# A change to a kernel

A Trainium2 kernel in raw Bass. Each change is traced through the code before it is run; then its result is given, and at the end why.

## The inputs

From the reference program:

~~~python
D_MODEL = 1024
BATCH = 1
SEQ = 256
DEPTH = 2
N_EVEN = (DEPTH + 1) // 2
N_ODD = DEPTH // 2
NORM_EPS = 1e-6
HG_DK = 128
HG_HEADS = D_MODEL // HG_DK
HG_WIDTH = HG_HEADS * HG_DK
HG_CHUNK = 64
SSM_HEADDIM = 64
SSM_HEADS = D_MODEL // SSM_HEADDIM
SSM_WIDTH = SSM_HEADS * SSM_HEADDIM
SSM_GROUPS = 2
SSM_STATE = 128
SSM_CONV = 4
SSM_CHUNK = 64
SSM_XBC = SSM_WIDTH + 2 * SSM_GROUPS * SSM_STATE
IN_SIZES = (HG_WIDTH, HG_WIDTH, HG_WIDTH, HG_WIDTH, SSM_WIDTH, SSM_XBC, SSM_HEADS)
IN_COLS = 4 * HG_WIDTH + SSM_WIDTH + SSM_XBC + SSM_HEADS
MIX_WIDTH = HG_WIDTH + SSM_WIDTH
RW_HEADSIZE = 64
RW_HEADS = D_MODEL // RW_HEADSIZE
RW_DECAY_LORA = 64
RW_AAA_LORA = 64
RW_GATE_LORA = 128
RW_GN_EPS = 64e-5
N_EXPERTS = 16
N_EXPERT_GROUPS = 4
EXPERTS_PER_GROUP = N_EXPERTS // N_EXPERT_GROUPS
TOP_K = 2
D_EXPERT = D_MODEL // 2
kernel_name = "hybrid_hgrn2_ssd_rwkv7_grouped_moe"
~~~

The reference program's inputs, by name, type and shape:

~~~text
x: float32 [1, 256, 1024]
c: float32 [1, 1024]
mod_w: float32 [2, 1024, 6144]
mod_b: float32 [2, 6144]
norm_w: float32 [2, 2, 1024]
hg_lb_logits: float32 [3, 1024]
ev_w_in: float32 [1, 1024, 6672]
ev_hg_norm: float32 [1, 1024]
ev_conv_w: float32 [1, 4, 1536]
ev_conv_b: float32 [1, 1536]
ev_dt_bias: float32 [1, 16]
ev_a_log: float32 [1, 16]
ev_d_skip: float32 [1, 16]
ev_ssm_norm: float32 [1, 1024]
ev_w_out: float32 [1, 2048, 1024]
od_mu: float32 [1, 6, 1024]
od_w_rkv: float32 [1, 3, 1024, 1024]
od_w_dec0: float32 [1, 1024]
od_w_dec1: float32 [1, 1024, 64]
od_w_dec2: float32 [1, 64, 1024]
od_a0: float32 [1, 1024]
od_a1: float32 [1, 1024, 64]
od_a2: float32 [1, 64, 1024]
od_g1: float32 [1, 1024, 128]
od_g2: float32 [1, 128, 1024]
od_k_k: float32 [1, 1024]
od_k_a: float32 [1, 1024]
od_r_k: float32 [1, 16, 64]
od_ln_w: float32 [1, 1024]
od_ln_b: float32 [1, 1024]
od_w_o: float32 [1, 1024, 1024]
router_w: float32 [1024, 16]
router_b: float32 [16]
moe_w1: float32 [2, 16, 1024, 512]
moe_w3: float32 [2, 16, 1024, 512]
moe_w2: float32 [2, 16, 512, 1024]
final_norm_w: float32 [1024]
~~~

## The kernel

This version passes the check below. Parts that the changes do not touch are left out, as marked.

~~~python
from contextlib import ExitStack
import concourse.bass as bass
from concourse import mybir
F32 = mybir.dt.float32
I32 = mybir.dt.int32
ALU = mybir.AluOpType
ACT = mybir.ActivationFunctionType
AX = mybir.AxisListType
P = 128
D = 1024
S = 256
KB = D // P
NT = S // P
# ... lines 14 to 16 left out
HEAD = 64
NH = D // HEAD
# ... lines 19 to 36 left out
def layout_vectors():
# ... lines 38 to 44 left out
    at = {}
    for g, rows in enumerate(groups):
        r = 0
        for name, n in rows:
# ... lines 49 to 64 left out
def trunk(nc, t, out):
    tiles = weight_tiles()
# ... lines 67 to 70 left out
    for stage in tiles:
        rows = []
        for n, tile in enumerate(stage):
            slot = n % SLOTS
            landed[slot] += n_dma.get(tile[0], 1)
            rows.append((tile, slot, landed[slot]))
        plan.append(rows)
        moe_base.append(list(landed))
        landed = [x + NE // 2 - (slot in BORROWED) for slot, x in enumerate(landed)]
    places = {(s, kind): [n for n, row in enumerate(rows) if row[0][0] == kind]
              for s, rows in enumerate(plan) for kind in {row[0][0] for row in rows}}
# ... lines 82 to 84 left out
    with ExitStack() as ctx:
# ... lines 86 to 90 left out
        bank = [ctx.enter_context(nc.psum_tensor(f"bank{i}", [P, W], F32)) for i in range(8)]
# ... lines 92 to 106 left out
        ident = sb("ident", [P, P])
# ... lines 108 to 238 left out
        sc_full = sem("sc_full")
        score_taken = sem("score_taken")
        cross_taken = sem("cross_taken")
# ... lines 242 to 247 left out
        w_full = sem("w_full")
        w_ready = sem("w_ready")
        u_full = sem("u_full")
        u_ready = sem("u_ready")
# ... lines 252 to 291 left out
        vN1 = buf(7).rearrange("p (t h n) -> p t h n", t=NT, h=NH)
        sgT = blocks(10)
        cum = arena[:, 12 * BUF:12 * BUF + KB * (S + 1)].rearrange("p (k s) -> p k s", k=KB)
        AR = buf(1, 2).rearrange("p (k t a s) -> p k t a s", k=KB, t=NT, a=2)
        rwB, rwK = by_tile(8), by_tile(6)
        oR = AR[:, :, :, 0, :]
        lora = [scratch[:, i * S:(i + 1) * S] for i in range(3)]
        bvN = buf(5).rearrange("p (t h n) -> p t h n", t=NT, h=NH)
        rinv = [arena[:, 12 * BUF + KB * (S + 1) + i * 2 * S:12 * BUF + KB * (S + 1) + (i + 1) * 2 * S]
                for i in range(2)]
        LT = weight(2).rearrange("p (u s) -> p u s", u=4 * KB)
        XT = weight(3).rearrange("p (u s) -> p u s", u=4 * KB)
        X = buf(11).rearrange("p (u s) -> p u s", u=4 * KB)
        diag = buf(7)[:, 0:1024].rearrange("p (u s) -> p u s", u=4 * KB)
        xt32 = arena[:, 12 * BUF + KB * (S + 1):12 * BUF + KB * (S + 1) + 1024].rearrange("p (u s) -> p u s", u=4 * KB)
        inner_tmp = scratch[:, 0:S]
        inner_flat = scratch[:, 3 * S:7 * S]
        inner = inner_flat.rearrange("p (s t) -> p s t", s=32)
        pslot = [weight(slot) for slot in (4, 5, 0, 1)]
        def part(pr, off, n):
# ... lines 312 to 319 stand in the diff
            return part(pr, 22, 1)
        def tm6(pr):
            return part(pr, 23, 2)
        def wv(pr, tt):
            return part(pr, 25 + tt, 1)
        def uneg(pr, tt):
# ... lines 326 to 331 stand in the diff
        VAR_BANK = (2, 3, 3, 3)
        BV_BANK = (0, 1, 6, 7)
        hN = buf(2).rearrange("p (t d) -> p t d", t=NT)
        m3 = buf(3)
        pick = m3[:, 0:2 * P].rearrange("p (t c) -> p t c", t=NT)
        pick2 = m3[:, 2 * P:4 * P].rearrange("p (t c) -> p t c", t=NT)
        spread = m3[:, 4 * P:6 * P]
        spread2 = m3[:, 6 * P:8 * P]
        hid = m3[:, 8 * P:12 * P]
        hsil = m3[:, 12 * P:16 * P]
        ymoe = buf(4)[:, 0:D]
        rows4 = buf(4)[:, D:D + 4 * S].rearrange("p (r s) -> p r s", r=4)
        hgT = buf(6)[:, 0:KB * P].rearrange("p (k c) -> p k c", k=KB)
        hidT = buf(6)[:, KB * P:KB * P + FB * P].rearrange("p (f c) -> p f c", f=FB)
        rt = buf(5)
        logit_const = scratch[:, 2 * S:2 * S + NE]
        rstd_cols = scratch[:, 2 * S + NE:2 * S + NE + NT]
        before = scratch[:, 2 * S + 32:2 * S + 48].rearrange("p (j i) -> p j i", j=4)
# ... lines 350 to 365 left out
        def _(sp):
            def load(tile, slot):
                kind, l, j = tile
                if kind == "mod":
                    srcs = [(w_cols(slot), row_block(t["mod_w"][l])[:, :, j * W:(j + 1) * W])]
                elif kind == "in":
                    srcs = [(w_cols(slot), row_block(t["ev_w_in"][0])[:, :, j * W:(j + 1) * W])]
                elif kind == "out":
                    srcs = [(w_rows(slot), row_block(t["ev_w_out"][0])[:, 4 * j:4 * j + 4, :])]
                elif kind == "rkv":
                    srcs = [(w_cols(slot), row_block(t["od_w_rkv"][0, l])[:, :, j * W:(j + 1) * W])]
                elif kind == "wo":
                    srcs = [(w_rows(slot), row_block(t["od_w_o"][0])[:, 4 * j:4 * j + 4, :])]
                elif kind == "la":
# ... lines 380 to 383 left out
                elif kind == "lb":
# ... lines 385 to 389 left out
            def load_small():
                sp.dma_start(dt_bias[:], t["ev_dt_bias"].rearrange("a h -> h a")).then_inc(small_landed, 16)
                sp.dma_start(a_log[:], t["ev_a_log"].rearrange("a h -> h a")).then_inc(small_landed, 16)
                skip = t["ev_d_skip"].rearrange("a (j two) -> two (a j)", two=2)
                for hh in range(2):
                    sp.dma_start(dskip[hh * HEAD:(hh + 1) * HEAD, :],
                                  skip[hh:hh + 1, :].to_broadcast([HEAD, KB])).then_inc(small_landed, 16)
# ... lines 397 to 400 left out
            def wait_used(l, n):
                kind, l_mod, j = plan[l][n][0]
                at = places[l, kind].index(n)
                if kind == "mod":
                    sp.wait_ge(mod_full, 12 * l_mod + j + 1)
                elif kind == "in":
                    sp.wait_ge(proj_full, 2 * at + 2)
                elif kind in ("out", "wo"):
                    sp.wait_ge(tile_used, (USED[0] if l else 0) + at + 1)
                elif kind == "la":
                    sp.wait_ge(lora_full, 3)
                elif kind == "lb":
                    sp.wait_ge(proj_full, FULL_LORA)
                elif kind == "rkv":
                    sp.wait_ge(proj_full, FULL_LORA + 2 * at + 2)
            for l in range((NSUB + 1) // 2):
                base = M[l]
                for n, (tile, slot, _) in enumerate(plan[l]):
# ... lines 419 to 422 left out
                    elif l == 0 and n == 2:
                        sp.wait_ge(vec_landed, 16 * (len(VEC) - COND))
                    elif l > 0 and n == 0:
                        g_end = sp.value_load(tab_i[0:1, NE:NE + 1], min_val=NE // 2, max_val=NE)
                        sp.wait_ge(M[l - 1]["w1_done"], g_end)
                    elif l > 0 and n == 2:
                        sp.wait_ge(M[l - 1]["w3_done"], g_end)
                    elif l > 0 and n == 4:
# ... lines 431 to 438 left out
                def expert(pair, place, slot, signal):
                    kind, e = place // 2, place % 2
                    sp.dma_start((w_rows if kind == 2 else w_cols)(slot),
                                 row_block(t[names[kind]][l, 2 * pair + e])).then_inc(signal, 16)
# ... lines 443 to 445 left out
                for i, slot in enumerate([x for x in order if last[x] < first_out]):
                    wait_used(l, last[slot])
                    if l:
                        sp.wait_ge(ry_full, 5 + i)
                        if i == 2:
                            sp.wait_ge(u_ready, 16)
# ... lines 452 to 481 left out
                with sp.Fori(3, NE // 2) as i:
                    done = sp.value_load(tab_i[0:1, bass.ds(i + NE // 2, 1)], min_val=1, max_val=NE)
                    for slot in range(SLOTS):
                        kind, e = slot // 2, slot % 2
                        if kind == 0 and e == 0:
                            sp.wait_ge(base["w1_done"], done)
                        elif kind == 1 and e == 0:
                            sp.wait_ge(base["w3_done"], done)
                        elif kind == 2 and e == 0:
                            sp.wait_ge(base["down_half"], done * 2)
                        sp.dma_start((w_rows if kind == 2 else w_cols)(slot), views[kind][:, bass.ds(2 * i + e, 1)]
# ... lines 493 to 498 left out
        def _(pool):
# ... lines 500 to 504 left out
            link(pool.memset(ident[:], 0.0))
            link(pool.affine_select(out=ident[:], in_=ident[:], compare_op=ALU.not_equal, fill=1.0, base=0,
# ... lines 507 to 510 left out
            for hh in range(2):
                link(pool.memset(halves[hh * HEAD:(hh + 1) * HEAD, hh:hh + 1], 1.0))
            for strip in range(4):
                fs = slice(32 * strip, 32 * (strip + 1))
                link(pool.tensor_copy(strip_sum[fs, :], ident[fs, 32 * strip:32 * strip + NE]))
            link(pool.memset(same_head[:], 0.0))
            for hh in range(2):
                fs = slice(hh * HEAD, (hh + 1) * HEAD)
                link(pool.memset(same_head[fs, fs], 1.0))
# ... lines 520 to 538 left out
            link(pool.tensor_tensor(strict[:], causal[:], ident[:], ALU.subtract))
            inner = [ident[:]] + [tri[:, i, :] for i in range(6)]
# ... lines 541 to 545 left out
            for i, h in enumerate(HALVES + [P]):
                e = buf(eT[i % 2]).rearrange("p (b two h) -> p b two h", two=2, h=h)
                b = buf(5).rearrange("p (b two h) -> p b two h", two=2, h=h)
                kv = buf(4).rearrange("p (b two h) -> p b two h", two=2, h=h)
# ... lines 550 to 566 left out
            pool.wait_ge(proj_full, FULL_LORA + 4)
            pool.memset(weight(3), 0.0)
            pool.wait_ge(a_ready, 4)
            for tt in range(NT):
                mid = cum[:, :, tt * P + MID:tt * P + MID + 1].to_broadcast([P, KB, P])
                ins = pool.tensor_tensor(by_tile(10)[:, :, tt, :], cum[:, :, 1 + tt * P:1 + (tt + 1) * P], mid,
                                         ALU.subtract)
            ins.then_inc(rw_diff, 1)
            pool.memset(buf(11), 0.0)
            pool.wait_ge(rw_exp, 4)
            pool.wait_ge(proj_evac, 26 + 12 + 8)
            pool.tensor_tensor(AR[:, :, :, 1, :], by_tile(5), by_tile(10), ALU.mult).then_inc(r_ready, 1)
            pool.wait_ge(keys_ready, 2)
            for pr in range(KB):
                if pr == 1:
                    pool.wait_ge(r_ready, 1)
                    pool.tensor_tensor(by_tile(10), AR[:, :, :, 1, :], rwK, ALU.mult).then_inc(r_ready, 1)
                if pr < 4:
                    pool.wait_ge(proj_full, FULL_LORA + 6 + 2 * pr)
                else:
                    pool.wait_ge(sc_full, 6 * (pr - 4) + 6)
                for which, keys in ((0, rwK), (1, rwB)):
                    ins = pool.tensor_scalar(kcross(pr, which), keys[:, pr, 0, :], kmid[:, pr:pr + 1], None, ALU.mult)
                ins.then_inc(kc_ready, 1)
            expert_norm(3)
        @block.tensor
        def _(pe):
            pe.wait_ge(basics, 1)
            def norm(k, after_sums=None):
                parts, total = norm_banks(k)
                if k == 0:
                    pe.wait_ge(vec_cols, 1)
                for b in range(KB):
                    pe.wait_ge(sq_ready, 4 * k + b // 2 + 1)
                    strip = b % 4
                    mm = pe.matmul(parts[32 * strip:32 * (strip + 1), :], ones[:, 0:32], squares[:, b, :],
                                   start=(b < 4), stop=(b >= 4))
                mm.then_inc(parts_full, 1)
# ... lines 605 to 648 left out
            def modulation(m, row_bank):
# ... lines 650 to 653 left out
                for r in range(2):
                    for c in range(4):
                        k = 4 * r + c
                        mm = pe.matmul(row_bank[32 * c:32 * (c + 1), :], slide[g][:, k, 31 - i:63 - i],
                                       w_cols(slot)[:, k, :], start=(m == a and r == 0), stop=(m == b - 1 and r == 1),
                                       skip_group_check=True)
# ... lines 660 to 667 left out
            def out_projection(stage, first, n, srcs, ready):
                for j in range(n):
                    ready(j)
                    _, slot = take(stage, first + j)
                    for d in range(KB):
                        for kk in range(4):
                            mm = pe.matmul(bank[d // 2][:, (d % 2) * S:(d % 2 + 1) * S],
                                           w_rows(slot)[:, kk, d * P:(d + 1) * P], srcs(4 * j + kk),
                                           start=(j == 0 and kk == 0 and d % 2 == 0),
                                           stop=(j == n - 1 and kk == 3), skip_group_check=True)
                    mm.then_inc(tile_used, 1)
            pe.wait_ge(cond_landed, 16 * COND)
            pe.transpose(bank[4][:, P:2 * P], vrows[:, 1, :], ident[:]).then_inc(vec_T, 1)
            pe.wait_ge(x_landed, 16)
            for k in range(KB):
                for tt in range(NT):
                    mm = pe.transpose(bank[k // 2][:, (k % 2) * S + tt * P:(k % 2) * S + (tt + 1) * P],
                                      xN[:, tt, k * P:(k + 1) * P], ident[:])
# ... lines 686 to 688 left out
            for g in (0, 2):
                mm = pe.transpose(bank[5][:, g * P:(g + 1) * P], vrows[:, g, :], ident[:])
# ... lines 691 to 705 left out
            def diagonal():
                pe.wait_ge(proj_evac, 8)
                pe.wait_ge(k_ready, 1)
                for r in range(2):
                    for tt in range(NT):
                        ps = score_bank()
                        for h in range(4):
                            ss = slice(tt * P, (tt + 1) * P)
# ... lines 714 to 716 left out
            def level_scores(i):
# ... lines 718 to 721 left out
                if h < P:
                    for tt in range(NT):
                        ps = score_bank()
                        for hh in range(KB):
                            et = e[:, hh, tt * P:(tt + 1) * P]
                            right = et.rearrange("p (b two h) -> p b two h", two=2, h=h)[:, :, 1, :]
# ... lines 728 to 739 left out
            for n in range(13):
# ... lines 741 to 747 left out
                elif MOD_FIRST + n == 12:
# ... lines 749 to 761 left out
            for u in range(4):
                if u >= 2:
                    pe.wait_ge(o_evac, u - 1)
                elif u == 0:
                    pe.wait_ge(dtz, 1)
                for c in range(2):
                    h = 2 * u + c
                    hs = slice(h * P, (h + 1) * P)
# ... lines 770 to 776 left out
            for a in range(2):
                for tt in range(NT):
                    mm = pe.transpose(bank[4][:, (2 * a + tt) * NH:(2 * a + tt + 1) * NH],
                                      dts[:, 3 + a, tt * P:(tt + 1) * P], ident[0:NH, 0:NH])
# ... lines 781 to 783 left out
            for u in range(4):
# ... lines 785 to 788 left out
                for c in range(4):
                    mm = pe.transpose(ps[:, c * P:(c + 1) * P],
                                      xpad[:, 4 * half + c, TAPS - 1 + tt * P:TAPS - 1 + (tt + 1) * P], ident[:])
# ... lines 792 to 811 left out
            def decay_row(h):
                if h >= 2:
                    pe.wait_ge(dec_diff, h - 1)
                pe.matmul(bank[4 + h % 2][:, 0:S], ident[0:NH, h:h + 1].to_broadcast([NH, P]), dts[:, 4, :],
                          start=True, stop=True).then_inc(row_full, 1)
            def head_out(h):
# ... lines 818 to 821 left out
                o = bank[6 + pr % 2][c * HEAD:(c + 1) * HEAD, :]
                m = dec[:, h % NDEC, :]
                hs = slice(h * HEAD, (h + 1) * HEAD)
                pe.matmul(o[:, 0:S], xdt[:, 0, hs], m[:, 0:S], start=True, stop=True)
                pe.matmul(o[:, P:S], xdt[:, 1, hs], m[:, S:S + P], start=False, stop=True,
                          skip_group_check=True).then_inc(y_full, 1)
# ... lines 828 to 844 left out
            def moe(l, k):
# ... lines 846 to 849 left out
                pe.matmul(bank[4][:, 0:NE], ident[:], router_b[:], start=False, stop=True).then_inc(m["const_full"], 1)
                def logits(first, last):
                    for kk in range(first, last):
                        for tt in range(NT):
                            pe.matmul(bank[5][:, tt * NE:(tt + 1) * NE], xT[:, kk, tt * P:(tt + 1) * P],
                                      router_w[:, kk, NE:2 * NE], start=(kk == 0 and tt == 0), stop=(kk == KB - 1),
                                      skip_group_check=True)
# ... lines 857 to 859 left out
                for tt in range(NT):
                    mm = pe.matmul(bank[5][:, 2 * NE + tt:2 * NE + tt + 1], norm_rstd[:, tt * P:(tt + 1) * P],
                                   ident[:, 0:1], start=False, stop=True, skip_group_check=True)
# ... lines 863 to 871 left out
                def scatter(half, first=False, last=False):
                    for d in range(4 * half, 4 * half + 4):
                        mm = pe.matmul(bank[d // 2][:, (d % 2) * S:(d % 2 + 1) * S], ymoe[:, d * P:(d + 1) * P],
                                       spread, start=(first and d % 2 == 0), stop=last, skip_group_check=True)
# ... lines 876 to 884 left out
                pe.matmul(bank[5][:, 0:2 * NE], strict[:], sel, start=True, stop=False, skip_group_check=True)
                pe.matmul(bank[5][:, 2 * NE:3 * NE], ones[:, 0:P], sel[:, NE:2 * NE], start=False, stop=False,
                          skip_group_check=True)
                pe.matmul(bank[5][:, NE:3 * NE], ones[:, 0:P], sel[:, 0:NE].unsqueeze(1).to_broadcast([P, 2, NE]),
                          start=False, stop=True, skip_group_check=True).then_inc(m["rank_full"], 1)
                pe.wait_ge(m["const_evac"], l + 1)
                for u in range(4):
# ... lines 892 to 894 left out
                    for c in range(4):
                        pe.wait_ge(h_ready, 4 * k + (4 * half + c) // 2 + 1)
                        mm = pe.transpose(bank[HN_BANK[u]][:, c * P:(c + 1) * P],
                                          hT[:, 4 * half + c, tt * P:(tt + 1) * P], ident[:])
                    mm.then_inc(m["hN_full"], 1)
                pe.wait_ge(m["hN_evac"], 4 * l + 4)
                for half in range(2):
                    pe.wait_ge(m["slots_ready"], 2 * l + half + 1)
                    for i in range(2):
                        for tt in range(NT):
                            r = 2 * (1 - half) + i
                            mm = pe.matmul(bank[4 + half][:, i * S + tt * P:i * S + (tt + 1) * P],
                                           tok4[:, tt, r:r + 1].to_broadcast([P, P]), ident[:], start=True, stop=True)
# ... lines 908 to 913 left out
                def block_of_slots(g, slots, landed_wait):
# ... lines 915 to 933 left out
                    for f in range(FB):
                        mm = pe.transpose(bank[4][:, f * P:(f + 1) * P], hid[:, f * P:(f + 1) * P], ident[:])
# ... lines 936 to 950 left out
                for pair in range(2):
                    n = pe.value_load(tab_i[0:1, pair:pair + 1], min_val=1, max_val=4)
                    g0 = pe.value_load(tab_i[0:1, NE // 2 + pair:NE // 2 + pair + 1], min_val=0, max_val=NE)
                    def landed_wait(place, pair=pair):
                        if pair and place in BORROWED:
                            pe.wait_ge(ahead_landed, 16 * len(BORROWED) * (l + 1))
                        else:
                            pe.wait_ge(tile_landed[place], (lo[place] + pair + 1) * 16)
                    with pe.Fori(0, n) as j:
                        block_of_slots(g0 + j, tuple(SLOTS + x if x in BORROWED else x for x in ring_slots) if pair
# ... lines 961 to 975 left out
            if NSUB >= 3:
# ... lines 977 to 1011 left out
                def key_products(j):
# ... lines 1013 to 1015 left out
                    for pr in (2 * j, 2 * j + 1):
                        for tt in range(NT):
                            for hh in range(2):
                                fs = slice(hh * HEAD, (hh + 1) * HEAD)
                                v = (2 * (pr % 2) + tt) * P
                                mm = pe.matmul(bank[4 + 2 * (j % 2) + hh][:, v:v + P], rwB[fs, pr, tt, :],
                                               AR[fs, pr, tt, 0, :], start=True, stop=True)
# ... lines 1023 to 1034 left out
                        project_T(slot, mixed[(3 + n) % 2], between=between)
                pe.wait_ge(mix_ready, 7)
                rkv(0, 0)
                rkv(0, 1, early_lengths)
                pe.wait_ge(mix_ready, 8)
                rkv(1, 0, late_lengths)
                pe.wait_ge(kk_max, 4)
                for j in range(4):
                    key_products(j)
                rkv(1, 1)
                pe.wait_ge(mix_ready, 9)
                rkv(2, 0)
                rkv(2, 1)
                def score_fill(pr, f):
                    n = 3 * pr + f
                    if f == 2:
# ... lines 1051 to 1059 stand in the diff
                            ps = bank[fill_banks(n)[hh]]
# ... lines 1061 to 1072 stand in the diff
                def t5(pr):
                    if pr >= 2:
                        pe.wait_ge(inv_ready, solved(pr - 2, 1))
                    ps = bank[2 + pr % 2]
                    for u in range(4):
                        U = 4 * pr + u
                        for b in (0, 2):
                            mm = pe.matmul(ps[q32[b + 1], 32 * u:32 * (u + 1)], LT[q32[b], U, q32[b + 1]],
                                           X[q32[b], U, 0:32], start=True, stop=True)
                    mm.then_inc(mid_full, 1)
                def x5(pr):
                    pe.wait_ge(mid_ready, solved(pr, 0))
                    ps = bank[2 + pr % 2]
                    for u in range(4):
                        U = 4 * pr + u
                        us = slice(P + 32 * u, P + 32 * (u + 1))
# ... lines 1089 to 1093 left out
                def t6(pr):
                    pe.wait_ge(inv_ready, solved(pr, 0))
                    for u in range(4):
                        U = 4 * pr + u
                        mm = pe.matmul(bank[2 + pr % 2][MID:P, 2 * P + MID * u:2 * P + MID * (u + 1)],
                                       LT[0:MID, U, MID:P], X[0:MID, U, :], start=True, stop=True)
                    mm.then_inc(mid_full, 1)
                def x6(pr):
                    pe.wait_ge(mid_ready, solved(pr, 1))
                    for u in range(4):
                        U = 4 * pr + u
                        mm = pe.matmul(bank[2 + pr % 2][0:MID, 2 * P + MID * u:2 * P + MID * (u + 1)],
                                       tm6(pr)[MID:P, MID * u:MID * (u + 1)], XT[MID:P, U, MID:P],
                                       start=True, stop=True)
                    mm.then_inc(inv_full, 1)
# ... lines 1109 to 1132 stand in the diff
                                       start=True, stop=True)
                    mm.then_inc(u_full, 1)
                def outputs(pr):
                    def step(cols, keys, scores, first, last):
                        for hh in range(2):
                            o = bank[4 + pr % 2][hh * HEAD:(hh + 1) * HEAD, 2 * P:4 * P]
                            mm = pe.matmul(o[:, cols], keys(hh), scores(hh), start=first, stop=last)
                        return mm
                    pe.wait_ge(u_ready, solved(pr, 1))
                    pe.wait_ge(score_taken, 4 * pr + 4)
                    v = lambda tt: lambda hh: vN1[:, tt, 2 * pr + hh, :]
                    un = lambda tt: lambda hh: uneg(pr, tt)[:, hh * HEAD:(hh + 1) * HEAD]
                    one, two = slice(0, P), slice(P, S)
                    step(one, v(0), lambda hh: sc(pr, 1, 0, hh), True, False)
# ... lines 1147 to 1154 stand in the diff
                        mm = pe.matmul(bank[MEAN_BANK[u]][:, c * S:(c + 1) * S], same_head[:], oR[:, 2 * u + c, :, :],
                                       start=True, stop=True)
                    mm.then_inc(mean_full, 1)
                def head_var(u):
                    pe.wait_ge(squares_ready, 2 + u)
                    for c in range(2):
                        mm = pe.matmul(bank[VAR_BANK[u]][:, c * S:(c + 1) * S], same_head[:],
                                       blocks(3)[:, 2 * u + c, :], start=True, stop=True)
                    mm.then_inc(var_full, 1)
                def bonus_columns(half):
                    for pr in range(4 * half, 4 * half + 4):
                        for tt in range(NT):
                            mm = pe.transpose(bank[BV_BANK[pr // 2]][:, (pr % 2) * S + tt * P:(pr % 2) * S + (tt + 1) * P],
                                              bvN[:, tt, 2 * pr:2 * pr + 2, :].rearrange("p h n -> p (h n)"), ident[:])
                    mm.then_inc(bvT_full, 1)
                pe.wait_ge(inverted, 3)
                pe.wait_ge(proj_evac, FULL_LORA + 12)
                pe.wait_ge(lt_evac, 4)
                pe.wait_ge(r_ready, 1)
                pe.wait_ge(keys_ready, 2)
                for jj in range(-1, KB // 2 - 1):
                    now = (2 * jj, 2 * jj + 1) if jj >= 0 else ()
                    a, b = 2 * jj + 2, 2 * jj + 3
                    for pr in now:
                        solve_w(pr, 0)
                    t5(a)
                    t5(b)
                    score_fill(a, 0)
                    for pr in now:
                        solve_u(pr, 0)
# ... lines 1185 to 1200 stand in the diff
                    score_fill(b, 2)
                a, b = KB - 2, KB - 1
# ... lines 1203 to 1215 stand in the diff
                pe.wait_ge(score_taken, 4 * KB)
                bonus_columns(0)
                solve_u(a, 1)
                solve_u(b, 1)
                head_var(0)
                head_var(1)
                outputs(a)
                outputs(b)
                pe.wait_ge(ry_ready, 6)
                pe.wait_ge(stat_ln, 10)
                head_mean(2)
                bonus_columns(1)
                pe.wait_ge(stat_ln, 11)
                head_var(2)
                pe.wait_ge(ry_ready, 8)
# ... lines 1231 to 1239 left out
            for u in range(8):
                q, tt = u // 2, u % 2
                pe.wait_ge(h_ready, 4 * NSUB + q + 1)
                for c in range(2):
                    mm = pe.transpose(bank[u][:, c * P:(c + 1) * P],
                                      hT[:, 2 * q + c, tt * P:(tt + 1) * P], ident[:])
                mm.then_inc(o_full, 1)
        @block.scalar
        def _(act):
# ... lines 1249 to 1267 left out
            def mod_evac(g, row_bank):
                act.wait_ge(mod_full, MOD_GROUPS[g][1])
                act.activation(mod_rows[g], row_bank[:], ACT.Copy).then_inc(mod_row, 1)
            def norm_root(k, meanwhile=None):
                act.preload_act_table_set("natural_log_exp_and_others")
                parts, total = norm_banks(k)
                for u in range(4):
                    if k == 0:
# ... lines 1276 to 1278 left out
                        act.activation(flat(xT), bank[u][:], ACT.Copy).then_inc(xT_evac, 1)
# ... lines 1280 to 1286 left out
                act.activation(norm_parts, parts, ACT.Copy).then_inc(parts_evac, 1)
# ... lines 1288 to 1318 left out
            def evacuate(dst, func=ACT.Copy, **kw):
# ... lines 1320 to 1323 left out
            def evac_T(dst, first, func=ACT.Copy):
# ... lines 1325 to 1344 left out
            def evac_xbc(first):
                for u in range(2):
# ... lines 1347 to 1350 left out
                    act.activation(xpad[:, b:b + 2, TAPS - 1:],
                                   bank[n % 4][:].rearrange("p (k s) -> p k s", k=2), ACT.Copy).then_inc(proj_evac, 1)
# ... lines 1353 to 1379 left out
            for u in range(4):
                act.wait_ge(o_full, u + 1)
                dst = lambda x: x[:, 2 * u:2 * u + 2, :].rearrange("p k s -> p (k s)")
                act.activation(dst(oa), bank[6 + u % 2][:], ACT.Copy)
# ... lines 1384 to 1401 left out
            def moe(l, k):
                m = M[l]
                def take_const():
                    act.wait_ge(m["const_full"], l + 1)
                    act.activation(logit_const, bank[4][:, 0:NE], ACT.Copy).then_inc(m["const_evac"], 1)
# ... lines 1407 to 1418 left out
                for u in range(4):
                    half, tt = u // 2, u % 2
                    act.wait_ge(m["hN_full"], 4 * l + u + 1)
                    act.activation(hN[:, tt, half * W:(half + 1) * W], bank[HN_BANK[u]][:], ACT.Copy).then_inc(m["hN_evac"], 1)
                for half in range(2):
                    act.wait_ge(m["slot_full"], 2 * l + half + 1)
                    r = 2 * (1 - half)
                    ins = act.activation(rows4[:, r:r + 2, :].rearrange("p r s -> p (r s)"),
                                         bank[4 + half][:], ACT.Copy)
                ins.then_inc(m["rows_ready"], 1)
                def take_a():
                    act.activation(hgT[:, 0:4, :].rearrange("p k c -> p (k c)"), bank[6][:],
                                   ACT.Copy).then_inc(m["hga_ready"], 1)
# ... lines 1432 to 1435 left out
                with act.Fori(0, total) as g:
# ... lines 1437 to 1441 left out
                    act.activation(hidT[:, :, :].rearrange("p f c -> p (f c)"), bank[4][:],
                                   ACT.Copy).then_inc(m["hidT_ready"], 1)
                    act.wait_ge(m["down_half"], g * 2 + 1)
                    act.wait_ge(m["scat_done"], g + 2)
                    act.activation(ymoe[:, 0:W], bank[5][:], ACT.Copy).then_inc(m["y0_ready"], 1)
            if NSUB >= 2:
                moe(0, 1)
            if NSUB >= 3:
                norm(2)
                lora_func = [ACT.Tanh, ACT.Copy, ACT.Sigmoid]
                for i, (dst, bias) in enumerate(((sgT, "od_w_dec0"), (aT, "od_a0"), (ggT, None))):
# ... lines 1453 to 1455 left out
                    for u in range(4):
                        n = evac[0]
                        act.wait_ge(proj_full, n + 1)
                        if bias is None:
                            ins = act.activation(dst[:, 2 * u:2 * u + 2, :].rearrange("p k s -> p (k s)"),
                                                 bank[n % 4][:], ACT.Copy)
# ... lines 1462 to 1475 left out
                def evac_keys(u):
                    n = evac[0]
                    act.wait_ge(proj_full, n + 1)
                    act.activation(k1T[:, 2 * u:2 * u + 2, :].rearrange("p k s -> p (k s)"), bank[n % 4][:], ACT.Copy)
                    if u == 0:
                        act.wait_ge(keys_ready, 1)
                    for c in range(2):
                        b = 2 * u + c
                        act.activation(kkT[:, b, :], bank[n % 4][:, c * S:(c + 1) * S], ACT.Copy,
# ... lines 1485 to 1493 left out
                def evac_products(j):
                    act.wait_ge(lt_full, j + 1)
                    for hh in range(2):
                        dst = LT[:, 8 * j:8 * j + 8, :].rearrange("p (v h) s -> p v h s", h=2)[:, :, hh, :]
                        ins = act.activation(dst, bank[4 + 2 * (j % 2) + hh][:].rearrange("p (v s) -> p v s", v=4),
                                             ACT.Copy, scale=-1.0)
                    ins.then_inc(lt_evac, 1)
                def evac_values(j):
                    for tt in range(NT):
                        evacuate(vN1[:, tt, 8 * j:8 * j + 8, :].rearrange("p h n -> p (h n)"))
# ... lines 1504 to 1521 left out
                act.wait_ge(inverted, 2)
                for b in range(4):
                    fs = slice(32 * b, 32 * (b + 1))
                    ins = act.activation(XT[fs, :, fs], xt32[fs], ACT.Copy)
                ins.then_inc(xt_ready, 1)
                act.wait_ge(inverted, 3)
                act.activation(X[32:64, :, 32:64], X[32:64, :, 0:32], ACT.Copy).then_inc(xt_ready, 1)
                evac_values(1)
                def middle5(pr):
                    act.wait_ge(mid_full, solved(pr, 0))
                    for fs in (slice(32, 64), slice(96, P)):
                        ins = act.activation(tm5(pr)[fs, :], bank[2 + pr % 2][fs, 0:P], ACT.Copy)
                    ins.then_inc(mid_ready, 1)
                def middle6(pr):
                    act.wait_ge(mid_full, solved(pr, 1))
                    act.activation(tm6(pr)[MID:P, :], bank[2 + pr % 2][MID:P, 2 * P:4 * P],
# ... lines 1538 to 1551 stand in the diff
                                   scale=-1.0).then_inc(u_ready, 1)
                def deviation(u):
                    act.wait_ge(mean_used, u + 1)
                    act.activation(by_tile(3)[:, 2 * u:2 * u + 2, :, :], oR[:, 2 * u:2 * u + 2, :, :],
                                   ACT.Square).then_inc(squares_ready, 1)
                def head_root(u):
                    act.wait_ge(var_full, u + 1)
                    logarithm(pairs_of(3)[u], bank[VAR_BANK[u]][:], 1.0 / HEAD, eps_col[:, 1:2])
                    inverse_roots([pairs_of(3)[u]], 9 + u)
# ... lines 1561 to 1578 stand in the diff
                head_root(2)
                deviation(3)
                head_root(3)
            if NSUB >= 4:
                moe(1, 3)
            norm(NSUB)
            for u in range(8):
                q, tt = u // 2, u % 2
                act.wait_ge(o_full, 4 + u + 1)
                act.activation(hN[:, tt, 2 * q * P:(2 * q + 2) * P], bank[u][:, 0:S],
                               ACT.Copy).then_inc(o_evac, 1)
        @block.vector
        def _(dve):
            count = [0]
            def link(ins):
                count[0] += 1
# ... lines 1595 to 1665 left out
            def level_diff(i):
                h = (HALVES + [P])[i]
                e = buf(eT[i % 2]).rearrange("p (b two h) -> p b two h", two=2, h=h)
                b = buf(5).rearrange("p (b two h) -> p b two h", two=2, h=h)
# ... lines 1670 to 1673 left out
            def level_mult(i):
                h = (HALVES + [P])[i]
                e = buf(eT[i % 2]).rearrange("p (b two h) -> p b two h", two=2, h=h)
                q = buf(2).rearrange("p (b two h) -> p b two h", two=2, h=h)
# ... lines 1678 to 1680 left out
            def level_take(i):
                h = HALVES[i]
                for tt in range(NT):
# ... lines 1684 to 1686 left out
                    dst = scd[:, tt, :, :].rearrange("p u (b two h) -> p u b two h", two=2, h=h)[:, :, :, 1, :]
                    mk = level[:, i, :].rearrange("p (b two h) -> p b two h", two=2, h=h)[:, :, 1, :]
# ... lines 1689 to 1693 left out
            for r in range(2):
                for tt in range(NT):
                    m = 2 * r + tt
                    dve.wait_ge(score_full, m + 1)
                    tt_(scd[:, tt, 4 * r:4 * r + 4, :], bank[4 + m % 2][:].rearrange("p (u s) -> p u s", u=4),
                        ident[:].unsqueeze(1).to_broadcast([P, 4, P]), ALU.mult).then_inc(score_evac, 1)
# ... lines 1700 to 1738 left out
            for u in range(4):
                tt, half = u // 2, u % 2
                dve.wait_ge(xs_full, u + 1)
                tt_(xdt[:, tt, half * W:(half + 1) * W].rearrange("p (h n) -> p h n", n=HEAD),
                    bank[[5, 6, 7, 5][u]][:].rearrange("p (h n) -> p h n", n=HEAD),
                    dtN[:, 0, tt, 8 * half:8 * half + 8].unsqueeze(2).to_broadcast([P, 8, HEAD]),
# ... lines 1745 to 1807 left out
            def moe(l, k):
# ... lines 1809 to 1817 left out
                for where, low in ((slice(0, 2 * NE), -0.6), (slice(2 * NE, 3 * NE), -0.05)):
# ... lines 1819 to 1920 left out
            if NSUB >= 3:
# ... lines 1922 to 1971 left out
                def key_scale(u):
                    v = slice(2 * u * S, (2 * u + 2) * S)
# ... lines 1974 to 1977 left out
                def key_first(u):
                    tt_(AR[:, 2 * u:2 * u + 2, :, 0, :], by_tile(11)[:, 2 * u:2 * u + 2, :, :],
# ... lines 1980 to 1998 left out
                quad = [slice(32 * b, 32 * (b + 1)) for b in range(4)]
                for j in range(4):
                    dve.wait_ge(lt_evac, j + 1)
                    us = slice(8 * j, 8 * j + 8)
# ... lines 2003 to 2018 left out
                def two(mask):
                    return mask[:].unsqueeze(1).to_broadcast([P, 2, P])
                def by_head(pr, off, hh):
                    return part(pr, off, 4).rearrange("p (t h s) -> p t h s", t=2, h=2)[:, :, hh, :]
                def take_keys(pr):
                    for hh in range(2):
                        n = 3 * pr
                        dve.wait_ge(sc_full, 2 * n + hh + 1)
                        ps = bank[fill_banks(n)[hh]][:].rearrange("p (t a s) -> p t a s", t=2, a=2)
                        tt_(by_head(pr, 0, hh), ps[:, :, 0, :], two(strict), ALU.mult)
                        tt_(by_head(pr, 4, hh), ps[:, :, 1, :], two(causal), ALU.mult).then_inc(score_taken, 1)
                def take_b(pr):
                    for hh in range(2):
                        n = 3 * pr + 1
                        dve.wait_ge(sc_full, 2 * n + hh + 1)
                        ps = bank[fill_banks(n)[hh]][:, 0:2 * P].rearrange("p (t s) -> p t s", t=2)
                        tt_(by_head(pr, 8, hh), ps, two(causal), ALU.mult).then_inc(score_taken, 1)
                def take_x5(pr):
                    dve.wait_ge(inv_full, solved(pr, 0))
                    us = slice(4 * pr, 4 * pr + 4)
# ... lines 2039 to 2044 left out
                def take_x6(pr):
                    dve.wait_ge(inv_full, solved(pr, 1))
# ... lines 2047 to 2054 left out
                def take_mean(u):
# ... lines 2056 to 2058 left out
                    stt(v, four(bank[MEAN_BANK[u]][:]), -1.0 / HEAD, v, ALU.mult, ALU.add).then_inc(mean_used, 1)
# ... lines 2060 to 2075 left out
                tt_(bvN, vN1, beta[:].rearrange("p (t h) -> p t h", t=NT).unsqueeze(3).to_broadcast(
                    [P, NT, NH, HEAD]), ALU.mult).then_inc(bv_ready, 1)
# ... lines 2078 to 2085 left out
                for half in range(2):
# ... lines 2087 to 2097 left out
                    v = slice(half * 4 * S, (half + 1) * 4 * S)
# ... lines 2099 to 2109 left out
def kernel(**inputs):
# ... lines 2111 to 2115 left out
    for name in INPUTS:
        a = np.ascontiguousarray(inputs[name])
        arrays[f"in_{name}"] = a
        args[name] = nc.dram_tensor(f"in_{name}", a.shape, mybir.dt.from_np(a.dtype), kind="ExternalInput").ap()
    out = nc.dram_tensor("out_0", (1, S, D), F32, kind="ExternalOutput").ap()
# ... lines 2121 to 2123 left out
~~~

## The check

Each version is built for the chip and then run in the instruction-level simulator with its race detector on. The run must end, and the outputs must be finite and agree with the reference within bounds. A version can fail by a data race, a semaphore race, a deadlock, NaN or inf, wrong values, a read of memory that it has not written, or a refusal by the build. The simulator fills memory that was never written with NaN and refuses most reads of bytes that still belong to an earlier tile. The race detector takes semaphore waits and drains, with what follows from them, as order. Queue order serves between TensorE's matmuls and transposes, except in the row-tile case below; on another engine it does not order a compute instruction's write after an earlier compute instruction's read, whatever the distance. It also counts as data races, when nothing orders them, two engines on one PSUM bank and 32-partition quadrant, reads included; two matmuls from different row tiles of one tiling mode into one bank and quadrant; and two Pool instructions in which different Q7 cores both read or both write the same 16 partitions, the cores being counted from each operand's start partition. A wait on an engine's compute instruction covers its earlier compute instructions. Most reads of SBUF or PSUM bytes last written under another tensor's name are refused, padding included.

## Change 1, to the kernel above

~~~diff
--- before.py
+++ after.py
@@ -312,8 +312,10 @@
             return pslot[pr % 4][:, off * P:(off + n) * P]
         def sc(pr, kind, tt, hh):
             return part(pr, kind * 4 + tt * 2 + hh, 1)
-        def scro(pr, kind, hh):
-            return part(pr, 12 + kind * 2 + hh, 1)
+        def keyT(pr, which):
+            return part(pr, 12 + which, 1)
+        def state(pr):
+            return part(pr, 14, 1)[:, 0:HEAD]
         def kcross(pr, which):
             return part(pr, 20 + which, 1)
         def tm5(pr):
@@ -326,6 +328,8 @@
             return part(pr, 27 + tt, 1)
         def solved(pr, step):
             return 4 * (pr // 2) + 2 * step + pr % 2 + 1
+        def stepped(pr, step):
+            return 6 * (pr // 2) + 2 * step + pr % 2 + 1
         def fill_banks(n):
             return (6, 7) if n % 2 else (0, 1)
         MEAN_BANK = (2, 3, 2, 2)
@@ -1051,9 +1055,14 @@
                         pe.wait_ge(score_taken, 4 * pr + 2)
                         pe.wait_ge(kc_ready, pr + 1)
                     elif pr and f:
-                        pe.wait_ge(cross_taken, 2 * pr)
+                        pe.wait_ge(cross_taken, pr)
                     elif pr:
                         pe.wait_ge(score_taken, 4 * pr)
+                    if f == 2:
+                        for which in range(2):
+                            pe.transpose(bank[fill_banks(n)[0]][:, which * P:(which + 1) * P], kcross(pr, which),
+                                         ident[:]).then_inc(sc_full, 1)
+                        return
                     for half in range(2):
                         for hh in range(2):
                             fs = slice(hh * HEAD, (hh + 1) * HEAD)
@@ -1061,12 +1070,9 @@
                             if f == 0:
                                 mm = pe.matmul(ps[:, half * S:(half + 1) * S], rwK[fs, pr, half, :],
                                                AR[fs, pr, half, :, :], start=True, stop=True)
-                            elif f == 1:
+                            else:
                                 mm = pe.matmul(ps[:, half * P:(half + 1) * P], rwB[fs, pr, half, :],
                                                AR[fs, pr, half, 1, :], start=True, stop=True)
-                            else:
-                                mm = pe.matmul(ps[:, half * S:(half + 1) * S], kcross(pr, half)[fs, :],
-                                               AR[fs, pr, 1, :, :], start=True, stop=True)
                             if half:
                                 mm.then_inc(sc_full, 1)
                 q32 = [slice(32 * b, 32 * (b + 1)) for b in range(4)]
@@ -1109,24 +1115,33 @@
                 def solve_w(pr, tt):
                     bw = bank[4 + pr % 2]
                     if tt:
-                        pe.wait_ge(u_ready, solved(pr, 0))
-                        pe.wait_ge(cross_taken, 2 * pr + 2)
+                        pe.wait_ge(w_ready, stepped(pr, 1))
                     else:
                         pe.wait_ge(score_taken, 4 * pr + 2)
                         if pr >= 2:
                             pe.wait_ge(ry_ready, pr - 1)
                     for hh in range(2):
-                        o = bw[:, hh * HEAD:(hh + 1) * HEAD]
-                        h = 2 * pr + hh
-                        mm = pe.matmul(o, sc(pr, 0, tt, hh), vN1[:, tt, h, :], start=True, stop=(tt == 0))
-                        if tt:
-                            pe.matmul(o, scro(pr, 0, hh), vN1[:, 0, h, :], start=False, stop=False)
-                            mm = pe.matmul(o, scro(pr, 2, hh), uneg(pr, 0)[:, hh * HEAD:(hh + 1) * HEAD],
-                                           start=False, stop=True)
+                        mm = pe.matmul(bw[:, hh * HEAD:(hh + 1) * HEAD], sc(pr, 0, tt, hh), vN1[:, tt, 2 * pr + hh, :],
+                                       start=(hh == 0), stop=(tt == 0), skip_group_check=True)
+                    if tt:
+                        for hh in range(2):
+                            fs = slice(hh * HEAD, (hh + 1) * HEAD)
+                            mm = pe.matmul(bw[:, fs], AR[fs, pr, 1, 0, :], state(pr)[fs, :], start=False, stop=True,
+                                           skip_group_check=True)
+                    mm.then_inc(w_full, 1)
+                def solve_state(pr):
+                    pe.wait_ge(cross_taken, pr + 1)
+                    pe.wait_ge(u_ready, solved(pr, 0))
+                    for which in range(2):
+                        for hh in range(2):
+                            fs = slice(hh * HEAD, (hh + 1) * HEAD)
+                            mm = pe.matmul(bank[4 + pr % 2][fs, 0:HEAD], keyT(pr, which)[:, fs],
+                                           uneg(pr, 0)[:, fs] if which else vN1[:, 0, 2 * pr + hh, :],
+                                           start=(which == 0), stop=(which == 1))
                     mm.then_inc(w_full, 1)
                 def solve_u(pr, tt):
                     pe.wait_ge(inv_ready, solved(pr, 1))
-                    pe.wait_ge(w_ready, solved(pr, tt))
+                    pe.wait_ge(w_ready, stepped(pr, 2 * tt))
                     for hh in range(2):
                         mm = pe.matmul(bank[4 + pr % 2][:, P + hh * HEAD:P + (hh + 1) * HEAD],
                                        XT[:, 4 * pr + 2 * tt + hh, :], wv(pr, tt)[:, hh * HEAD:(hh + 1) * HEAD],
@@ -1147,8 +1162,8 @@
                     step(one, un(0), lambda hh: sc(pr, 2, 0, hh), False, True)
                     step(two, v(1), lambda hh: sc(pr, 1, 1, hh), True, False)
                     step(two, un(1), lambda hh: sc(pr, 2, 1, hh), False, False)
-                    step(two, v(0), lambda hh: scro(pr, 1, hh), False, False)
-                    mm = step(two, un(0), lambda hh: scro(pr, 3, hh), False, True)
+                    rows = lambda hh: slice(hh * HEAD, (hh + 1) * HEAD)
+                    mm = step(two, lambda hh: state(pr)[rows(hh), :], lambda hh: AR[rows(hh), pr, 1, 1, :], False, True)
                     mm.then_inc(ry_full, 1)
                 def head_mean(u):
                     for c in range(2):
@@ -1185,16 +1200,18 @@
                     x5(a)
                     x5(b)
                     score_fill(a, 1)
+                    for pr in now:
+                        solve_state(pr)
                     score_fill(a, 2)
+                    t6(a)
+                    t6(b)
                     for pr in now:
                         solve_w(pr, 1)
-                    t6(a)
-                    t6(b)
                     score_fill(b, 0)
+                    x6(a)
+                    x6(b)
                     for pr in now:
                         solve_u(pr, 1)
-                    x6(a)
-                    x6(b)
                     score_fill(b, 1)
                     for pr in now:
                         outputs(pr)
@@ -1203,13 +1220,15 @@
                 solve_w(a, 0)
                 solve_w(b, 0)
                 pe.wait_ge(r_ready, 2)
-                pe.wait_ge(cross_taken, 2 * KB)
+                pe.wait_ge(cross_taken, KB)
                 head_sums(bank[6], by_tile(10)).then_inc(bonus_full, 1)
                 solve_u(a, 0)
                 solve_u(b, 0)
                 pe.wait_ge(ry_ready, 4)
                 head_mean(0)
                 head_mean(1)
+                solve_state(a)
+                solve_state(b)
                 solve_w(a, 1)
                 solve_w(b, 1)
                 pe.wait_ge(bv_ready, 1)
@@ -1538,14 +1557,14 @@
                                    ACT.Copy).then_inc(mid_ready, 1)
                 def cross_copy(pr):
                     n = 3 * pr + 2
-                    for hh in range(2):
-                        act.wait_ge(sc_full, 2 * n + hh + 1)
-                        act.activation(part(pr, 12, 8).rearrange("p (q h s) -> p q h s", q=4, h=2)[:, :, hh, :],
-                                       bank[fill_banks(n)[hh]][:].rearrange("p (q s) -> p q s", q=4),
-                                       ACT.Copy).then_inc(cross_taken, 1)
+                    act.wait_ge(sc_full, 2 * n + 2)
+                    act.activation(part(pr, 12, 2), bank[fill_banks(n)[0]][:, 0:2 * P], ACT.Copy).then_inc(cross_taken, 1)
                 def take_w(pr, tt):
-                    act.wait_ge(w_full, solved(pr, tt))
+                    act.wait_ge(w_full, stepped(pr, 2 * tt))
                     act.activation(wv(pr, tt), bank[4 + pr % 2][:, 0:P], ACT.Copy).then_inc(w_ready, 1)
+                def take_state(pr):
+                    act.wait_ge(w_full, stepped(pr, 1))
+                    act.activation(state(pr), bank[4 + pr % 2][:, 0:HEAD], ACT.Copy).then_inc(w_ready, 1)
                 def take_u(pr, tt):
                     act.wait_ge(u_full, solved(pr, tt))
                     act.activation(uneg(pr, tt), bank[4 + pr % 2][:, P:2 * P], ACT.Copy,
@@ -1561,18 +1580,27 @@
                 for jj in range(-1, KB // 2):
                     now = (2 * jj, 2 * jj + 1) if jj >= 0 else ()
                     ahead = (2 * jj + 2, 2 * jj + 3) if jj < KB // 2 - 1 else ()
-                    for tt in range(NT):
-                        for pr in now:
-                            take_w(pr, tt)
-                        for pr in ahead:
-                            (middle6 if tt else middle5)(pr)
-                        if tt and not ahead:
-                            deviation(0)
-                            deviation(1)
-                        for pr in now:
-                            take_u(pr, tt)
-                        for pr in ahead[tt:tt + 1]:
-                            cross_copy(pr)
+                    for pr in now:
+                        take_w(pr, 0)
+                    for pr in ahead:
+                        middle5(pr)
+                    for pr in now:
+                        take_u(pr, 0)
+                    for pr in now:
+                        take_state(pr)
+                    for pr in ahead[0:1]:
+                        cross_copy(pr)
+                    for pr in ahead:
+                        middle6(pr)
+                    for pr in now:
+                        take_w(pr, 1)
+                    if not ahead:
+                        deviation(0)
+                        deviation(1)
+                    for pr in now:
+                        take_u(pr, 1)
+                    for pr in ahead[1:2]:
+                        cross_copy(pr)
                 head_root(0)
                 head_root(1)
                 deviation(2)
~~~

### Trace

1. The hunks in order.
- Names: `scro` (parts 12..19) gives way to `keyT` (parts 12, 13) and `state` (part 14, 64 columns).
- `stepped(pr, step)`: three counts per `pr` for `w_full` and `w_ready`.
- `score_fill`: `cross_taken` wait becomes `pr`; `f == 2` becomes two transposes of `kcross` into `bank[fill_banks(n)[0]]`, one `sc_full` increment each.
- The old cross matmuls are removed.
- `solve_w`: new waits, `start=(hh == 0)`, and for `tt == 1` two K=64 matmuls into `bw[:, fs]`. New `solve_state` into `bank[4 + pr % 2][fs, 0:HEAD]`. `solve_u` waits `stepped`.
- `outputs`: last step uses `state` and `AR[..., 1, 1, :]`.
- The TensorE loop is reordered, with `solve_state` added there and in the tail, and `cross_taken` waited to `KB` in the tail.
- ScalarE: `cross_copy` is one copy, `take_w` recounted, `take_state` new, the loop reordered.

2. Do the `w_full` and `w_ready` counts match? For the pair (0, 1), TensorE issues `solve_w(0,0)`, `solve_w(1,0)`, `solve_state(0)`, `solve_state(1)`, `solve_w(0,1)`, `solve_w(1,1)`, giving 1..6. `stepped(0,0)=1`, `stepped(1,0)=2`, `stepped(0,1)=3`, `stepped(1,1)=4`, `stepped(0,2)=5`, `stepped(1,2)=6`. ScalarE issues `take_w(·,0)`, `take_state`, `take_w(·,1)` in the same order. Pair (2, 3) gives 7..12 and pair (6, 7) gives 19..24; the tail keeps the same order. Each semaphore has one incrementing engine among the printed lines. The counts agree.

3. `sc_full` and `cross_taken`. `sc_full` still gains two per fill, six per `pr`. `cross_copy(0)` waits `2*2+2 = 6`, the second transpose. `cross_taken` gains one per `pr`, ending at 8 = `KB`. `score_fill(1,1)` has n=4, banks (0,1); bank 0 was filled by `score_fill(0,2)` (n=2) and read by `cross_copy(0)`, so the wait `cross_taken >= 1` covers it. Bank 1 was last read by `take_keys(0)`, covered by the earlier `score_taken >= 2` in `score_fill(0,2)`. For pr=1, n=5 gives bank 6; `score_taken >= 6` covers both halves of `take_keys(1)`, which read banks 6 and 7. The Pool wait `sc_full >= 6*(pr-4)+6` still marks the last TensorE read of `kcross(pr-4)`. These waits hold.

4. Is there a cycle in the new orders? Trip jj=0 on TensorE: `solve_state(0)` needs `cross_taken >= 1` (trip −1) and `u_ready >= 1` from `take_u(0,0)`, which needs `solve_u(0,0)`, issued earlier. `take_state` follows, then `cross_copy(2)` needs `score_fill(2,2)`, next on TensorE. `middle6` needs `t6`, issued before `solve_w(·,1)`. `solve_w(0,1)` needs `w_ready >= 3` from `take_state(0)`, ahead of all those on ScalarE. `x6` needs `middle6`. `solve_u(0,1)` needs `take_w(0,1)`. In the tail, `deviation(0)` needs `mean_used`, following `head_mean(0)`, which TensorE issues before `solve_state`. The full VectorE order is left out. No cycle appears in the printed lines.

5. Bank `4 + pr % 2` across engines. `solve_state(0)` writes bank 4 after `u_ready >= 1`; that wait covers `take_u(0,0)` and the earlier `take_w(0,0)`. `take_state(0)` reads after `w_full >= 3`. `solve_w(0,1)` writes after `w_ready >= 3`. `take_w(0,1)` reads after `w_full >= 5`, the increment on the last matmul. `solve_u(0,1)` writes after `w_ready >= 5`. The removed `u_ready` wait of `solve_w(pr,1)` moved to `solve_state`. Every TensorE/ScalarE pair on the bank is ordered.

6. Writers of the new names. `keyT` is `part(pr, 12, 2)`, written by `cross_copy(pr)`, read after `cross_taken >= pr+1`. `state(pr)` is written on all 128 partitions by `take_state`, from bank columns 0..63 that `solve_state` wrote for partitions 0..63 and 64..127. Reuse by `pr+4`: `take_state(4)` follows `w_full`, incremented by a TensorE instruction after `outputs(0)`, so that read is covered. `cross_copy(4)` likewise follows `solve_state(0)` through `sc_full`. Nothing is read unwritten.

7. Written-bits. The Trainium skill, "PSUM — Partial Sum Buffer", states that a first matmul clears the bits of the whole bank on the quadrants it writes, and a later one overwrites where the bit is clear. In `solve_w`, hh=0 clears quadrants 0..3 and writes columns 0..63; hh=1 with `start=False` overwrites columns 64..127; the two state matmuls add. In `solve_state`, hh=0 clears quadrants 0, 1 and hh=1 clears quadrants 2, 3, so `which=1` adds in both. The sums are formed as intended.

8. The arithmetic. `keyT[s, k]` against `vN1[s, n]` and `uneg[s, n]` gives `state[k, n]`, summed over tile 0's tokens. `AR[fs, pr, 1, 0, :]` ([64, 128]) as lhsT with `state[fs, :]` ([64, 64]) gives [128, 64], equal to the old score product reassociated. In `outputs`, lhsT `state[rows, :]` with `AR[rows, pr, 1, 1, :]` gives [64, 128], fitting `o[:, two]`. Shapes and the partitions of both operands match.

9. Row tiles in `solve_w(pr, 1)`. The new lines are `pe.matmul(bw[:, fs], AR[fs, pr, 1, 0, :], state(pr)[fs, :], start=False, ...)` for hh = 0, 1. For pr=0: hh=0 takes operands from partitions 0..63 and writes bank 4, partitions 0..127, columns 0..63. hh=1 takes operands from partitions 64..127 and writes bank 4, partitions 0..127, columns 64..127. Both are K=64, M=128, so one tiling mode, with row positions 0 and 64. Both write all four quadrants of one bank. Is anything between them? No wait and no drain; the only increment is on the second. The same page of the Trainium skill states that different row tiles cannot access one bank at the same time, that software must synchronise them, and that disjoint columns do not avoid a collision. Queue order does not serve across row tiles of one tiling mode in one bank and quadrant. The neighbouring K=64 code separates such pairs by bank: `fill_banks(n)[hh]` and `bank[4 + 2 * (j % 2) + hh]`. Here both land in `bw`. This is a bank conflict, first at `solve_w(0,1)` in trip jj=0, and again for every pr up to 7.

10. The remaining row-tiled matmuls. In `outputs`, hh=0 uses rows 0..63 into partitions 0..63, and hh=1 uses rows 64..127 into partitions 64..127: different quadrants of the bank, so the pair is clear. `solve_state` uses full 128 rows with two column tiles. The transposes use full rows, fp32 in and out.

11. Weighing. Counts, orders, first writes and written-bits close in steps 2 to 8, and no refusal by the build shows in the printed lines. The pair in step 9 is unordered on every schedule and is reached early in the solve loop. The forecast is a data race reported on bank 4 between the two K=64 matmuls of `solve_w(0,1)`.

Verdict before the run: it fails with a data race (chance of passing: 5 in 100).

### Result

The version failed with a data race.

~~~text
PsumBankConflict: PSUM bank conflict (core 0): PE WRITE(bank4) and the earlier PE WRITE(bank4) both use PSUM bank 4, partitions 0-31, and nothing orders them: the earlier instruction is PE instruction #2189 and engine PE is only synchronized with PE instructions through #2172. PSUM collision: two Tensor Engine matmuls from different row tiles (stationary operands at SBUF partitions 0 and 64, tiling mode 64x128) write the same PSUM bank quadrant (partitions 0-127 and 0-127) without ordering. The PE array runs different row tiles of one tiling mode concurrently; on trn2 this is NRT error 1004 (PSUM_COLLISION) at 4 or more fp32 columns per matmul and silently wrong sums at 1-2 columns.
Prior Instruction I-2823 :  PE Matmult out=[dt.float32@bank4_set:[[512, 128], [1, 64]]] in=[dt.float32@ring_set+18176:[[24576, 64], [1, 64]], dt.float32@arena_set+2304:[[27684, 64], [1, 128]]] start_tensor_calc=False stop_tensor_calc=True tile_size=(64, 128) tile_position=(0, 0) 
Current Instruction I-2824 :  PE Matmult out=[dt.float32@bank4_set+64:[[512, 128], [1, 64]]] in=[dt.float32@ring_set+1591040:[[24576, 64], [1, 64]], dt.float32@arena_set+1774080:[[27684, 64], [1, 128]]] start_tensor_calc=False stop_tensor_calc=True tile_size=(64, 128) tile_position=(64, 0)  update:S[w_full]++1
~~~

## Trying a fix

Step 9 found this: I-2823 and I-2824 are the hh = 0 and hh = 1 state matmuls of `solve_w(0, 1)`, at `tile_position` (0, 0) and (64, 0), on bank 4. They need completion order; a wait on `w_full` between them gives it without another bank or semaphore.

~~~diff
--- before.py
+++ after.py
@@ -331,4 +331,6 @@
         def stepped(pr, step):
             return 6 * (pr // 2) + 2 * step + pr % 2 + 1
+        def filled(pr, step):
+            return 8 * (pr // 2) + (2 * step + pr % 2 + 1 if step < 2 else 6 + 2 * (pr % 2))
         def fill_banks(n):
             return (6, 7) if n % 2 else (0, 1)
@@ -1129,4 +1131,7 @@
                             mm = pe.matmul(bw[:, fs], AR[fs, pr, 1, 0, :], state(pr)[fs, :], start=False, stop=True,
                                            skip_group_check=True)
+                            if hh == 0:
+                                mm.then_inc(w_full, 1)
+                                pe.wait_ge(w_full, filled(pr, 2) - 1)
                     mm.then_inc(w_full, 1)
                 def solve_state(pr):
@@ -1561,8 +1566,8 @@
                     act.activation(part(pr, 12, 2), bank[fill_banks(n)[0]][:, 0:2 * P], ACT.Copy).then_inc(cross_taken, 1)
                 def take_w(pr, tt):
-                    act.wait_ge(w_full, stepped(pr, 2 * tt))
+                    act.wait_ge(w_full, filled(pr, 2 * tt))
                     act.activation(wv(pr, tt), bank[4 + pr % 2][:, 0:P], ACT.Copy).then_inc(w_ready, 1)
                 def take_state(pr):
-                    act.wait_ge(w_full, stepped(pr, 1))
+                    act.wait_ge(w_full, filled(pr, 1))
                     act.activation(state(pr), bank[4 + pr % 2][:, 0:HEAD], ACT.Copy).then_inc(w_ready, 1)
                 def take_u(pr, tt):
~~~

The hh = 0 matmul completes before hh = 1 starts, since the wait needs its increment. `w_full` now gains eight per pair: two for `solve_w(pr, 0)`, two for `solve_state`, then 5 and 6 for the even pr and 7 and 8 for the odd one. `filled` gives 1, 3, 6 and 2, 4, 8. `w_ready` keeps `stepped`. The risks are a waiter on `w_full` in a left-out line and a later fault hidden so far; both look small. Chance of passing: 86 in 100.

The patched version passed the check.

The run confirms that the wait on `w_full` orders the two state matmuls and that the counts of `filled` fit the check; the patched version was not run on a chip. The patch cures the fault and keeps the change whole. It gives up the overlap of the two row tiles. The pass also bears out the forecast that no left-out waiter on `w_full` upsets the recount. No other printed place needs the same mend.

## Why change 1 failed

The rule is in the Trainium skill, "PSUM — Partial Sum Buffer": different row tiles may not write one bank and quadrant at once, and software must order them; at 64 columns per matmul a chip would raise error 1004. Before the change, `solve_w` used only full-row matmuls in `bw`, and the K=64 cross matmuls went to two banks through `fill_banks(n)[hh]`.

The trace in hindsight. The forecast was right, and step 9 decided it. Step 4 rested on the left-out VectorE order and said so; the patched version keeps the change's order of work and ran to its end. Step 10 cleared the hh pair in `outputs` against each other only and did not test them against the full-row matmuls issued just before; the patched version keeps those lines and passed. It also keeps the matmuls and flags of steps 7 and 8, and its outputs agreed with the reference. The counts of step 2 hold for the failing version; in the patched version those of `w_full` are recounted by `filled`, and those of `w_ready` stand.

To carry over. When a change adds matmuls whose operands are sliced to start at different partitions (K=64 at 0 and 64), list the bank and quadrants each one writes. If two such row tiles of one tiling mode share a bank and quadrant, disjoint columns and queue order do not separate them.
